# A change to a kernel

A Trainium2 kernel in raw Bass. Each change is traced through the code before it is run; then its result is given, and at the end why.

## The inputs

From the reference program:

~~~python
D_MODEL = 1024
BATCH = 1
SEQ = 1024
DEPTH = 1
HEAD_DIM = 64
N_Q_HEADS = 8
N_KV_HEADS = 2
GROUP = N_Q_HEADS // N_KV_HEADS
ATTN_WIDTH = N_Q_HEADS * HEAD_DIM
KV_WIDTH = N_KV_HEADS * HEAD_DIM
WINDOW = 128
BLOCK = 128
ROPE_THETA = 10000.0
LRU_WIDTH = D_MODEL // 2
LRU_HEADS = 8
LRU_BLOCK = LRU_WIDTH // LRU_HEADS
LRU_C = 8.0
CONV_WIDTH = 4
N_EXPERTS = 32
TOP_K = 4
D_EXPERT = D_MODEL
SWIGLU_LIMIT = 7.0
SWIGLU_ALPHA = 1.702
MOE_CHUNK = 128
NORM_EPS = 1e-6
NEG_INF = -1e30
IN_SPLITS = (ATTN_WIDTH, KV_WIDTH, KV_WIDTH, LRU_WIDTH, LRU_WIDTH, D_MODEL, D_MODEL)
IN_WIDTH = sum(IN_SPLITS)
kernel_name = "hybrid_swa_sink_rglru_moe_block"
_drawn_inputs = setup_inputs
def setup_inputs(seed: int = 0) -> dict:
    key = jax.random.key(seed)
    ks = jax.random.split(key, 24)
    f32 = jnp.float32
    nrm = lambda k, shape, scale: jax.random.normal(k, shape, f32) * scale
    a0 = jax.random.uniform(ks[9], (DEPTH, LRU_WIDTH), f32, 0.9, 0.999)
    s0 = a0 ** (1.0 / LRU_C)
    lru_lambda = jnp.log(s0) - jnp.log1p(-s0)
    return {
        "x": nrm(ks[0], (BATCH, SEQ, D_MODEL), 1.0),
        "positions": jnp.broadcast_to(jnp.arange(SEQ, dtype=jnp.int32), (BATCH, SEQ)),
        "norm_mix_g": 1.0 + nrm(ks[1], (DEPTH, D_MODEL), 0.02),
        "w_in": nrm(ks[2], (DEPTH, D_MODEL, IN_WIDTH), D_MODEL ** -0.5),
        "conv_w": nrm(ks[3], (DEPTH, CONV_WIDTH, LRU_WIDTH), CONV_WIDTH ** -0.5),
        "conv_b": nrm(ks[4], (DEPTH, LRU_WIDTH), 0.01),
        "w_rg": nrm(ks[5], (DEPTH, LRU_HEADS, LRU_BLOCK, LRU_BLOCK), LRU_BLOCK ** -0.5),
        "b_rg": nrm(ks[6], (DEPTH, LRU_WIDTH), 0.01),
        "w_ig": nrm(ks[7], (DEPTH, LRU_HEADS, LRU_BLOCK, LRU_BLOCK), LRU_BLOCK ** -0.5),
        "b_ig": nrm(ks[8], (DEPTH, LRU_WIDTH), 0.01),
        "lru_lambda": lru_lambda,
        "attn_sinks": nrm(ks[10], (DEPTH, N_Q_HEADS), 0.5),
        "w_attn_o": nrm(ks[11], (DEPTH, ATTN_WIDTH, D_MODEL), ATTN_WIDTH ** -0.5),
        "w_lru_o": nrm(ks[12], (DEPTH, LRU_WIDTH, D_MODEL), LRU_WIDTH ** -0.5),
        "w_out": nrm(ks[13], (DEPTH, D_MODEL, D_MODEL), D_MODEL ** -0.5),
        "norm_ffn_g": 1.0 + nrm(ks[14], (DEPTH, D_MODEL), 0.02),
        "w_router": nrm(ks[15], (DEPTH, D_MODEL, N_EXPERTS), D_MODEL ** -0.5),
        "b_router": nrm(ks[16], (DEPTH, N_EXPERTS), 0.01),
        "w_gate_up": nrm(ks[17], (DEPTH, N_EXPERTS, D_MODEL, 2 * D_EXPERT), D_MODEL ** -0.5),
        "b_gate_up": nrm(ks[18], (DEPTH, N_EXPERTS, 2 * D_EXPERT), 0.01),
        "w_down": nrm(ks[19], (DEPTH, N_EXPERTS, D_EXPERT, D_MODEL), D_EXPERT ** -0.5),
        "b_down": nrm(ks[20], (DEPTH, N_EXPERTS, D_MODEL), 0.01),
        "norm_final_g": 1.0 + nrm(ks[21], (D_MODEL,), 0.02),
    }
def setup_inputs(seed=0):
    import zlib
    import numpy as np
    out = dict(_drawn_inputs(seed))
    spreads = {}
    factors = {'b_rg': 22.093,
     'b_ig': 7.015,
     'attn_sinks': 8.0,
     'b_gate_up': 8.0,
     'b_down': 8.0,
     'norm_final_g': 7.556}
    for name, (base, spread) in spreads.items():
        noise = np.random.default_rng([zlib.crc32(name.encode()), seed]).standard_normal(out[name].shape)
        drawn = base * np.exp(spread * noise) if base else spread * noise
        out[name] = __import__('jax').numpy.asarray(drawn.astype(out[name].dtype))
    for name, factor in factors.items():
        out[name] = (out[name] * factor).astype(out[name].dtype)
    return out
~~~

## The kernel

This version passes the check below. Parts that the changes do not touch are left out, as marked.

~~~python
import concourse.bass as bass
from concourse import mybir
from contextlib import ExitStack
import math
SEQ, D = 1024, 1024
P = 128
NT = SEQ // P
KD = D // P
HALF = 512
N_Q, N_KV, HD = 8, 2, 64
GROUP = N_Q // N_KV
QW, KVW, LW = N_Q * HD, N_KV * HD, D // 2
LM = LW // P
CONV = 4
NE, TOPK = 32, 4
# ... lines 16 to 18 left out
NU = 6
SLOTS = 8
# ... lines 21 to 23 left out
UNIT = KD * HALF
SHIFT = 4
SUBS = 24
NBUF = 4
# ... lines 28 to 47 left out
def hybrid_decoder_block(nc, x, positions, norm_mix_g, w_in, conv_w, conv_b, w_rg, b_rg, w_ig, b_ig,
# ... lines 49 to 69 left out
    with ctx:
# ... lines 71 to 75 left out
        def sub_unit(n):
            if n < 16:
                return n // 4, 2 * (n % 4)
            return 4 + (n - 16) // 2 % 2, 4 * ((n - 16) // 4) + 2 * (n % 2)
# ... lines 80 to 94 left out
        w_hi = over("w_hi", [P, NBUF, 2 * HALF], at_ring, 2 * UNIT)
        w_lo = over("w_lo", [P, NBUF, 2 * HALF], at_ring, 3 * UNIT)
# ... lines 97 to 102 left out
        def f32r_view(name, slot_, shape):
            return nc.alloc_sbuf_tensor_at(name, [P] + shape, f32r, offset=at_ring + 4 * int(slot_ * UNIT))
# ... lines 105 to 122 left out
        merged = unit_view(region_m[:, 0:KD * SEQ], KD)
# ... lines 124 to 132 left out
        place = [ring[:, (i + SHIFT) % SLOTS * UNIT:((i + SHIFT) % SLOTS + 1) * UNIT] for i in range(NU)]
# ... lines 134 to 159 left out
        g_hi = [over(f"g_hi{n}", [P, 2 * P], at_m, 7 * SEQ + n * 2 * P)[:] for n in range(2)]
        o_hi, o_lo = pieces("o_hi", OBUF, HALF), pieces("o_lo", OBUF, HALF)
        ow_hi = pieces("ow_hi", 2 * GROUP, P)
        bstage = half_slot(4, 2)[:, 0:3 * D]
# ... lines 164 to 170 stand in the diff
        h2T, gffn = take(D), take(D)
        logit = take(NT * NE).rearrange("p (t e) -> p t e", t=NT)
# ... lines 173 to 191 left out
        mask_b = scratch(NE * NT // 2).bitcast(bf16).rearrange("p (t e) -> p t e", t=NT)
        oh4 = scratch(NT * TOPK * NE).rearrange("p (t k e) -> p t k e", t=NT, k=TOPK)
        at_slot = scratch(NT * NE).rearrange("p (t e) -> p t e", t=NT)
# ... lines 195 to 207 left out
        ones_b, tri_b = sb("ones_b", [P, P], bf16), sb("tri_b", [P, P], bf16)
        iota_e = sb("iota_e", [P, NE])
# ... lines 210 to 230 left out
        def bank(n, count=1):
            return psum[:, n * HALF:(n + count) * HALF]
# ... lines 233 to 251 left out
        gate_mm, sgate_done, merged_done = (sem(n) for n in ("gate_mm", "sgate_done", "merged_done"))
        gate_hi, gate_lo, o_hi_done, o_lo_done, ow_hi_done, o_mm = (
            sem(n) for n in ("gate_hi", "gate_lo", "o_hi_done", "o_lo_done", "ow_hi_done", "o_mm"))
        wo_hi_done, wo_lo_done, m_hi_done, m_lo_done = (sem(n) for n in ("wo_hi_done", "wo_lo_done", "m_hi_done", "m_lo_done"))
        columns_done, columns_mm = sem("columns_done"), sem("columns_mm")
        bias_in, bias_done, filled = sem("bias_in"), sem("bias_done"), sem("filled")
        wo_mm, x2_done, h2_done, h2T_mm, h2T_done, logit_mm, logit_done = (
            sem(n) for n in ("wo_mm", "x2_done", "h2_done", "h2T_mm", "h2T_done", "logit_mm", "logit_done"))
# ... lines 260 to 266 left out
        rank_read, rowsT_mm, rowsT_done, meta_in, tmeta_in, add_at_done = (
            sem(n) for n in ("rank_read", "rowsT_mm", "rowsT_done", "meta_in", "tmeta_in", "add_at_done"))
        rows_in, trows_in = sem("rows_in"), sem("trows_in")
        hi_done, lo_done, sub_mm, rows_lo_done, act_lo_done = (
            sem(n) for n in ("hi_done", "lo_done", "sub_mm", "rows_lo_done", "act_lo_done"))
# ... lines 272 to 292 left out
        def _(sp):
# ... lines 294 to 331 left out
            for j in range(2, KD):
                sp.wait_ge(gate_mm, KD * (j - 1))
                gates(j)
            sp.wait_ge(gate_mm, KD * KD - KD // 2)
            sp.dma_start(wo_sb[0], w_out_v[:, :, 0:HALF]).then_inc(wo_in[0], 16)
            sp.wait_ge(gate_mm, KD * KD)
            sp.dma_start(wo_sb[1], w_out_v[:, :, HALF:D]).then_inc(wo_in[1], 16)
            sp.wait_ge(o_mm, 16 * KD)
            def unit(i, e):
                col = (0, D, HALF, D + HALF, 0, HALF)[i]
                src = wgu_v if i < 4 else wdn_v
                s_ = src[:, e, :, col:col + HALF] if isinstance(e, int) else (
                    src[:, ds(e, 1), :, col:col + HALF].rearrange("p a k n -> p (a k) n"))
                sp.dma_start(wu[i], s_).then_inc(w_arrived[i], 16)
            sp.wait_ge(xb_in[0], 16)
# ... lines 347 to 352 stand in the diff
                sp.wait_ge(acc_out[q], 16 * (NT // 2))
                sp.wait_ge(h2_out[q], 16 * (NT // 2))
            for i in range(2):
                unit(i, 0)
            sp.wait_ge(rows_in, 16)
# ... lines 358 to 388 left out
        def _(pe):
            mm = nc.tensor.matmul
# ... lines 391 to 403 left out
            def branch(n):
# ... lines 405 to 408 left out
                if kind in ("r", "i"):
                    if kind == "r" and th == 0:
                        pe.wait_ge(conv_done, m + 1)
                    mm(bank(4 + n % 4), bd[:, "ri".index(kind), m, :], xc[:, m, toks], start=True, stop=True).then_inc(branch_mm, 1)
# ... lines 413 to 432 left out
            def project_kv(b, ks):
                if b >= 1 and ks[0] == 0:
                    pe.wait_ge(rope_k_done, b)
                    pe.wait_ge(v_done, b)
                toks = slice(b * P, (b + 1) * P)
                for k in ks:
                    if b == 0:
                        pe.wait_ge(in_lo_done, 2 * KD + k + 1)
                    h_, l_ = hT_hi[:, k, toks], hT_lo[:, k, toks]
                    last = three(bank(1)[:, 0:2 * KVW], h_, l_, wkv_hi[:, k, :], wkv_lo[:, k, :], k == 0, k == KD - 1)
                if ks[-1] == KD - 1:
                    last.then_inc(kv_mm, 1)
# ... lines 445 to 466 left out
            def scores(b):
                pe.wait_ge(qkT_done, 2 * (b + 1))
                if b >= 1:
                    pe.wait_ge(score_read, 2 * b)
                if b >= 2:
                    pe.wait_ge(oT_done, b - 1)
                keys = [(0, 2, b % 4)] if b % 4 < 3 else [(0, 1, 3), (1, 1, 0)]
                for h in range(GROUP):
                    for at_, width, slot_ in keys:
                        for g in range(N_KV):
                            rows = slice(64 * g, 64 * g + 64)
                            c = h * 2 * P + at_ * P
                            last = mm(bank(2 + 2 * g, 2)[:, c:c + width * P], qT[rows, h, :],
                                      kT[rows, slot_ * P:(slot_ + width) * P], start=True, stop=True)
                last.then_inc(score_mm, 1)
# ... lines 482 to 509 left out
            def gate_piece(n):
# ... lines 511 to 516 left out
                for q in range(2):
                    if j >= 1 and k == 0:
                        pe.wait_ge(sgate_done, 4 * j - 2 + 2 * q)
                    cols = slice(q * P, (q + 1) * P)
                    for th in range(2):
                        mm(gate_bank(th, q), hi[:, cols], hT_hi[:, k, th * HALF:(th + 1) * HALF], start=first, stop=False)
                    for th in range(2):
                        mm(gate_bank(th, q), hi[:, cols], hT_lo[:, k, th * HALF:(th + 1) * HALF], start=False, stop=False)
                    for th in range(2):
                        last = mm(gate_bank(th, q), lo[:, cols], hT_hi[:, k, th * HALF:(th + 1) * HALF], start=False, stop=final)
# ... lines 527 to 532 stand in the diff
                project_q(s, range(4, 6))
                if s >= 2:
# ... lines 535 to 549 stand in the diff
            gate_piece(1)
            gate_piece(2)
# ... lines 552 to 560 left out
            def out_pieces(j, lo_, hi_):
                for p_ in range(16 * j + lo_, 16 * j + hi_):
# ... lines 563 to 566 left out
                    if p_ == 16 * j and j >= 1:
                        pe.wait_ge(merged_done, 2 * j)
                    pe.wait_ge(o_lo_done, p_ + 1)
# ... lines 570 to 572 left out
            for j in range(KD):
# ... lines 574 to 577 left out
                done = LEAD
                for k in range(KD):
# ... lines 580 to 586 stand in the diff
                    pe.wait_ge(h2T_done, 2 * t - 1)
                for k in range(KD):
                    last = tr(bank(4, 2)[:, k * P:(k + 1) * P], h2[t % 2][:, k * P:(k + 1) * P], ident[:])
                last.then_inc(h2T_mm, 1)
            def router_mm(t):
# ... lines 592 to 594 left out
                for k in range(KD):
                    q = k % QUART
                    last = mm(bank(6)[NE * q:NE * (q + 1), 0:P], wrt[:, k, :], h2T[:, k * P:(k + 1) * P],
                              start=(k < QUART), stop=(k >= QUART))
                last.then_inc(logit_mm, 1)
            def router_sum(t):
                pe.wait_ge(h2T_done, 2 * t + 2)
                mm(bank(6)[:, P:P + NE], part, eq[:], start=True, stop=True).then_inc(logit_mm, 1)
            def rank(t):
                pe.wait_ge(mask_done, t + 1)
                if t >= 1:
                    pe.wait_ge(rank_read, t)
                for s in range(t + 1):
                    last = mm(bank(7)[:, 0:NE], (tri_b if s == t else ones_b)[:], mask_b[:, s, :],
                              start=(s == 0), stop=(s == t))
                last.then_inc(rank_mm, 1)
            for t in range(NT + 3):
# ... lines 612 to 630 stand in the diff
                if 2 <= t < NT + 2:
                    router_sum(t - 2)
# ... lines 633 to 647 left out
            def rows_turn():
                for k in range(KD):
                    last = tr(bank(6, 2)[:, k * P:(k + 1) * P], rows_g[:, k * P:(k + 1) * P], ident[:])
                last.then_inc(rowsT_mm, 1)
            pe.sem_inc(sub_mm, NBUF)
            pe.sem_inc(tgate_mm)
# ... lines 654 to 665 stand in the diff
            BIAS_COL = (0, D, HALF, D + HALF, 2 * D, 2 * D + HALF)
            with pe.Fori(0, MAXS // GROUP_STEPS) as group:
                with pe.If(group * GROUP_STEPS < total):
                    with pe.Fori(0, GROUP_STEPS) as nth:
                        j = group * (GROUP_STEPS) + nth
                        with pe.If(j < total):
# ... lines 672 to 675 left out
                            def piece(n):
                                i, k0 = sub_unit(n)
# ... lines 678 to 681 left out
                                pe.wait_ge(hi_done, j * SUBS + n + 1)
                                for q in range(2):
                                    ks = slice((k0 + q) * P, (k0 + q + 1) * P)
# ... lines 685 to 687 left out
                                pe.wait_ge(lo_done, j * SUBS + n + 1)
# ... lines 689 to 705 left out
                            for n in range(SUBS):
# ... lines 707 to 722 left out
                                if n == NEXT_ROWS_AT:
                                    with pe.If(more > 0):
                                        wait_reg(pe, rows_in, j * 16 + 32)
# ... lines 726 to 750 left out
        def _(act):
# ... lines 752 to 824 left out
            def gate_high(n):
# ... lines 826 to 828 left out
                if n >= 2:
                    act.wait_ge(gate_mm, n - 1)
                act.activation(g_hi[n % 2], g_sb[j % 2][:, k, :], ACT.Copy, scale=gmix[:, k:k + 1]).then_inc(gate_hi, 1)
            def qkT_out(b):
# ... lines 833 to 835 left out
                act.activation(qT, bank(6), ACT.Copy).then_inc(qkT_done, 1)
                act.activation(kT[:, (b + 1) % 4 * P:((b + 1) % 4 + 1) * P], bank(7)[:, 0:P], ACT.Copy).then_inc(qkT_done, 1)
            def pT_out(b, g):
# ... lines 839 to 841 left out
                act.activation(pT[g], bank(6, 2), ACT.Copy).then_inc(pT_done, 1)
# ... lines 843 to 850 left out
            def oT_out(b):
# ... lines 852 to 854 left out
                act.activation(oT[:, :, b * P:(b + 1) * P], value_bank(b).rearrange("p (h q) -> p h q", h=GROUP),
                               ACT.Copy).then_inc(oT_done, 1)
# ... lines 857 to 878 left out
            def weight_high(r):
# ... lines 880 to 884 left out
                act.activation(ow_hi[r % 8], (wao_sb, wlo_sb)[q][:, k, j * P:(j + 1) * P], ACT.Copy).then_inc(ow_hi_done, 1)
            def out_high(p_):
                r, th = p_ // 2, p_ % 2
                k, q = r // 2 % 4, r % 2
                if p_ == 0:
                    act.wait_ge(oT_done, NT)
                if p_ >= OBUF:
                    act.wait_ge(o_mm, p_ - OBUF + 1)
                act.activation(o_hi[p_ % OBUF], (oT, lruT)[q][:, k, th * HALF:(th + 1) * HALF], ACT.Copy).then_inc(o_hi_done, 1)
            def sigmoids(j):
                act.wait_ge(gate_mm, KD * (j + 1))
                if j >= 1:
                    act.wait_ge(merged_done, 2 * j)
                for q in range(2):
                    for th in range(2):
# ... lines 900 to 905 stand in the diff
            for r in range(1, 8):
                weight_high(r)
            for p_ in range(OBUF):
                out_high(p_)
            for j in range(KD):
                last = j == KD - 1
                if not last:
# ... lines 913 to 919 stand in the diff
                for p_ in range(4, 7):
                    out_high(16 * j + p_)
# ... lines 922 to 931 left out
            def h2T_out(t):
# ... lines 933 to 935 left out
                act.activation(h2T, bank(4, 2), ACT.Copy).then_inc(h2T_done, 1)
            def part_out(t):
                act.wait_ge(logit_mm, 2 * t + 1)
                act.activation(part, bank(6)[:, 0:P], ACT.Copy).then_inc(h2T_done, 1)
            def wo_high(q):
                half = q // 4
                if q % 4 == 0:
                    act.wait_ge(wo_in[half], 16)
                    act.wait_ge(gate_mm, (KD * KD - KD // 2, KD * KD)[half])
                cols = slice((q % 4) * D, (q % 4 + 1) * D)
# ... lines 946 to 963 stand in the diff
                if t >= 2:
                    part_out(t - 2)
                act.wait_ge(x2_done, t + 1)
# ... lines 967 to 969 left out
                act.activation(h2[t % 2], xb[t % 2], ACT.Square, accum_out=ssq[:, 1, t:t + 1]).then_inc(ssq_done, 1)
                act.wait_ge(ssq_done, NT + t + 1)
                act.activation(rms[:, 1, t:t + 1], ssq[:, 1, t:t + 1], ACT.Sqrt, bias=eps[:], scale=1.0 / D).then_inc(rms_done, 1)
                if t + 2 < NT:
# ... lines 974 to 986 stand in the diff
            def rowsT_out():
                act.activation(rows_hi[:], bank(6, 2), ACT.Copy).then_inc(rowsT_done, 1)
            def high(n, j):
                i, k0 = sub_unit(n)
                if k0 == 0:
                    wait_reg(act, w_arrived[i], j * 16 + 16)
                act.wait_ge(sub_mm, j * SUBS + n + 1)
                act.activation(w_hi[:, n % NBUF, :], place[i][:, k0 * HALF:(k0 + 2) * HALF], ACT.Copy).then_inc(hi_done, 1)
# ... lines 995 to 1003 left out
            with act.Fori(0, MAXS // GROUP_STEPS) as group:
                with act.If(group * GROUP_STEPS < total):
                    with act.Fori(0, GROUP_STEPS // 2) as nth:
                        pair = group * (GROUP_STEPS // 2) + nth
                        for u in range(2):
                            j = pair * 2 + u
                            with act.If(j < total):
# ... lines 1011 to 1014 left out
                                def actT_out(half):
                                    act.wait_ge(actT_mm, j * 2 + half + 1)
                                    act.activation(act_hi[:, half * HALF:(half + 1) * HALF], bank(2 * half), ACT.Copy).then_inc(actT_done, 1)
# ... lines 1018 to 1021 left out
                                for n in range(NBUF, SUBS):
# ... lines 1023 to 1031 left out
                                    if n == 17:
                                        with act.If(tail > 0):
                                            wait_reg(act, trowsT_mm, before + 1)
                                            act.activation(rowsT_tail, bank(7)[:, 0:KD * TAIL], ACT.Copy).then_inc(trowsT_done, 1)
# ... lines 1036 to 1039 left out
                                with act.If(tail > 0):
                                    wait_reg(act, tactT_mm, before + 1)
                                    act.activation(actT_tail, bank(3)[:, 0:2 * P], ACT.Copy).then_inc(tactT_done, 1)
# ... lines 1043 to 1067 left out
        def _(pool):
# ... lines 1069 to 1097 left out
            g.memset(ones_b[:], 1.0).then_inc(small_built, 1)
# ... lines 1099 to 1124 left out
            pool.wait_ge(merged_done, 2 * KD)
            g.dma_start(gffn, norm_ffn_g[0][None, :].to_broadcast([P, D])).then_inc(gffn_in, 16)
            for t in range(2):
                g.dma_start(xb[t], x_t[t]).then_inc(xb_in[t], 16)
# ... lines 1129 to 1134 left out
            def scatter(t):
                pool.wait_ge(slot_done, t + 1)
                for k in range(TOPK):
                    g.indirect_dma_start(out=slot_tab, out_offset=bass.IndirectOffsetOnAxis(ap=slot_i[:, t, k:k + 1], axis=0),
                                         in_=entry[:, t, k, :], in_offset=None, bounds_check=NE * SEQ - 1,
                                         oob_is_err=False).then_inc(scattered, 16)
            pool.wait_ge(entry_built, 3)
            pool.wait_ge(filled, 16 * (NE * SEQ // (P * FILL)))
            for t in range(NT):
                pool.wait_ge(x2_done, t + 1)
                g.dma_start(acc_t[t], xb[t % 2]).then_inc(acc_out[t % 2], 16)
                pool.wait_ge(h2_done, t + 1)
                g.dma_start(h2_t[t], h2[t % 2]).then_inc(h2_out[t % 2], 16)
# ... lines 1148 to 1156 stand in the diff
            chunks = slot_tab[0:NE * SEQ].rearrange("(c s) w -> c s w", s=P)
            quarters = slot_tab[P:].rearrange("(c s) w -> c s w", s=TAIL)
            def gather(u):
                g.indirect_dma_start(out=rows_g, out_offset=None, in_=h2_rows,
                                     in_offset=bass.IndirectOffsetOnAxis(ap=meta[:, u, 0:1], axis=0),
                                     bounds_check=SEQ - 1, oob_is_err=False).then_inc(rows_in, 16)
            def tail_rows(u, e, c):
                for q in range(QUART):
                    g.dma_start(meta_t[TAIL * q:TAIL * (q + 1), u, :],
                                quarters[ds(e * (SEQ // TAIL) + c * QUART, 1)].rearrange("a s w -> (a s) w")).then_inc(tmeta_in, 16)
            def tail_gather(u, nth):
                wait_reg(pool, tmeta_in, nth * (16 * QUART) + 16 * QUART)
                g.tensor_tensor(out=add_at[:, u:u + 1], in0=meta_t[:, u, 2:3], in1=quart[:], op=ALU.add).then_inc(add_at_done, 1)
                g.indirect_dma_start(out=rows_tg[0:TAIL], out_offset=None, in_=h2_rows,
                                     in_offset=bass.IndirectOffsetOnAxis(ap=meta_t[0:TAIL, u, 0:1], axis=0),
# ... lines 1172 to 1177 stand in the diff
            for half in (slice(0, HALF), slice(HALF, 3 * QC), slice(3 * QC, D)):
                signal = tadded if half.start == 3 * QC else added
# ... lines 1180 to 1187 left out
            with pool.Fori(0, MAXS // GROUP_STEPS) as group:
                with pool.If(group * GROUP_STEPS < total):
                    with pool.Fori(0, GROUP_STEPS // 2) as nth:
                        pair = group * (GROUP_STEPS // 2) + nth
                        for u in range(2):
                            j = pair * 2 + u
                            with pool.If(j < total):
# ... lines 1195 to 1198 left out
                                with pool.If(more > 0):
                                    g.dma_start(meta[:, 1 - u, :], chunks[ds(e_next * (SEQ // P) + c_next, 1)].rearrange("a s w -> (a s) w")).then_inc(meta_in, 16)
# ... lines 1201 to 1211 left out
                                g.indirect_dma_start(out=acc_rows, out_offset=bass.IndirectOffsetOnAxis(ap=meta[:, u, 0:1], axis=0),
                                                     in_=yrow[u], in_offset=None, bounds_check=SEQ - 1, oob_is_err=False,
                                                     compute_op=ALU.add).then_inc(added, 16)
                                with pool.If(tail > 0):
                                    wait_reg(pool, add_at_done, before + 1)
                                    wait_reg(pool, ty_done, before + 2)
                                    g.indirect_dma_start(out=acc_rows.rearrange("t (q c) -> (t q) c", q=QUART),
                                                         out_offset=bass.IndirectOffsetOnAxis(ap=add_at[:, u:u + 1], axis=0),
                                                         in_=yrow_t, in_offset=None, bounds_check=SEQ * QUART - 1, oob_is_err=False,
                                                         compute_op=ALU.add).then_inc(tadded, 16)
# ... lines 1222 to 1224 left out
        def _(dve):
# ... lines 1226 to 1238 left out
            def hT_low(t):
                dve.wait_ge(hT_hi_done, t + 1)
                v.tensor_tensor(out=hT_lo[:, :, t * P:(t + 1) * P], in0=bank(2 * (t % 2), 2).rearrange("p (k n) -> p k n", k=KD),
                                in1=hT_hi[:, :, t * P:(t + 1) * P].bitcast(f32), op=ALU.subtract).then_inc(hT_lo_done, 1)
            in_at = [0]
            def in_low(dst, src, hi):
                for k in range(KD):
                    in_at[0] += 1
                    dve.wait_ge(in_hi_done, in_at[0])
                    v.scalar_tensor_tensor(out=dst[:, k, :], in0=src[:, k, :], scalar=gmix[:, k:k + 1], in1=hi[:, k, :].bitcast(f32),
                                           op0=ALU.mult, op1=ALU.subtract).then_inc(in_lo_done, 1)
# ... lines 1250 to 1329 left out
            def rope(b, heads, mm_done, rope_done):
# ... lines 1331 to 1343 left out
                v.tensor_tensor(out=qk[:, heads, 32:64], in0=pa, in1=pb, op=ALU.add).then_inc(rope_done, 1)
            def rope_q(b):
                rope(b, slice(0, N_Q), q_mm, rope_q_done)
            def rope_kv(b):
                rope(b, slice(N_Q, N_Q + N_KV), kv_mm, rope_k_done)
                v.tensor_copy(vrow[:, (b + 1) % 4, :], bank(1)[:, KVW:2 * KVW]).then_inc(v_done, 1)
            def score_scale(b, g):
# ... lines 1351 to 1353 left out
                v.scalar_tensor_tensor(out=prob_of(b, g), in0=bank(2 + 2 * g, 2).rearrange("p (h k) -> p h k", h=GROUP),
                                       scalar=HD ** -0.5, in1=bc((mask[:] if b else mask_first)[:, None, :], [P, GROUP, 2 * P]),
                                       op0=ALU.mult, op1=ALU.add).then_inc(score_read, 1)
            def score_max(b, g):
# ... lines 1358 to 1362 left out
                v.tensor_tensor(out=esink[:, hs], in0=sink[:, hs], in1=negm[:, hs], op=ALU.add).then_inc(negm_done, 1)
# ... lines 1364 to 1370 left out
            def gate_low(n):
                j, k = n // KD, n % KD
                dve.wait_ge(gate_hi, n + 1)
                v.scalar_tensor_tensor(out=g_lo[j % 2][:, k, :], in0=g_sb[j % 2][:, k, :], scalar=gmix[:, k:k + 1],
                                       in1=g_hi[n % 2].bitcast(f32), op0=ALU.mult, op1=ALU.subtract).then_inc(gate_lo, 1)
            def wo_low(q):
                half, cols = q // 4, slice((q % 4) * D, (q % 4 + 1) * D)
                dve.wait_ge(wo_hi_done, q + 1)
                v.tensor_tensor(out=wo_lo[half][:, cols], in0=wo_sb[half].rearrange("p k n -> p (k n)")[:, cols],
                                in1=wo_hi[half][:, cols].bitcast(f32), op=ALU.subtract).then_inc(wo_lo_done, 1)
# ... lines 1381 to 1386 left out
            def out_low(p_):
                r, th = p_ // 2, p_ % 2
                k, q = r // 2 % 4, r % 2
                dve.wait_ge(o_hi_done, p_ + 1)
                v.tensor_tensor(out=o_lo[p_ % OBUF], in0=(oT, lruT)[q][:, k, th * HALF:(th + 1) * HALF],
                                in1=o_hi[p_ % OBUF].bitcast(f32), op=ALU.subtract).then_inc(o_lo_done, 1)
            def bias_part(j):
                if j == 0:
                    dve.wait_ge(bias_in, 96)
                    then(v.tensor_scalar(bstage[0:96, D:2 * D], bstage[0:96, D:2 * D], 1.0, None, ALU.add))
                    then(v.tensor_copy(bias3[0:96, :], bstage[0:96, :]))
                if j in (1, 2):
                    cols = slice(3 * HALF * (j - 1), 3 * HALF * j)
                    then(v.tensor_tensor(out=bstage[0:96, cols], in0=bstage[0:96, cols], in1=bias3[0:96, cols], op=ALU.subtract))
                if j in (3, 4):
                    rows = slice(32 * (j - 2), 32 * (j - 1))
                    then(v.tensor_copy(bias3[rows, :], bstage[rows, :]))
                if j in (5, 6):
                    cols = slice(3 * HALF * (j - 5), 3 * HALF * (j - 4))
                    v.tensor_tensor(out=bstage[64:96, cols], in0=bstage[64:96, cols], in1=bias3[64:96, cols],
                                    op=ALU.subtract).then_inc(bias_done, 1)
            rope_kv(0)
# ... lines 1409 to 1414 stand in the diff
                    rope_q(s)
                score_scale(b, 0)
                score_scale(b, 1)
                if s == NT:
# ... lines 1419 to 1425 stand in the diff
                    gate_low(2)
                normalise(b, 0)
# ... lines 1428 to 1433 left out
            def merge(j, th):
                dve.wait_ge(o_mm, 16 * j + 12 + th + 1)
                dve.wait_ge(sgate_done, 4 * j + 4)
                mg = merged[:, j, th * HALF:(th + 1) * HALF]
                v.tensor_tensor(out=mg, in0=sgate[th][0], in1=bank((6 + 2 * th) % 8), op=ALU.mult)
# ... lines 1439 to 1444 stand in the diff
            for r in range(1, 8):
                weight_low(r)
            for p_ in range(OBUF):
                out_low(p_)
            for j in range(KD):
                last = j == KD - 1
                if not last:
# ... lines 1452 to 1463 stand in the diff
                    out_low(16 * j + p_)
                weight_low(8 * (j + 1))
# ... lines 1466 to 1478 left out
            def top(t):
                dve.wait_ge(logit_mm, 2 * t + 2)
                v.tensor_tensor(out=logit[:, t, :], in0=bank(6)[:, P:P + NE], in1=brt[:], op=ALU.add).then_inc(logit_done, 1)
                dve.wait_ge(logit_done, t + 1)
                then(v.max(top_v[:, t, :], logit[:, t, :]))
                v.tensor_tensor(out=gate4[:, t, :], in0=top_v[:, t, 0:TOPK], in1=bc(top_v[:, t, 0:1], [P, TOPK]),
                                op=ALU.subtract).then_inc(gexp_in, 1)
                then(v.max_index(top_i[:, t, :], top_v[:, t, :], logit[:, t, :]))
                then(v.tensor_copy(top_f[:, t, :], top_i[:, t, :]))
                then(v.tensor_tensor(out=oh4[:, t], in0=bc(iota_e[:, None, :], [P, TOPK, NE]),
                                     in1=bc(top_f[:, t, 0:TOPK, None], [P, TOPK, NE]), op=ALU.is_equal))
                with nc.allow_low_precision(reason="zeros and ones"):
                    v.tensor_reduce(out=mask_b[:, t, :], in_=oh4[:, t].rearrange("p k e -> p e k"), axis=AX,
                                    op=ALU.max).then_inc(mask_done, 1)
            def place_rows(t):
                dve.wait_ge(gexp_done, t + 1)
                then(v.reciprocal(gsum[:, t:t + 1], gsum[:, t:t + 1]))
                if t == 0:
                    dve.wait_ge(entry_built, 3)
                v.tensor_tensor(out=entry[:, t, :, 1].bitcast(f32), in0=gate4[:, t, :], in1=bc(gsum[:, t:t + 1], [P, TOPK]), op=ALU.mult)
                dve.wait_ge(rank_mm, t + 1)
                v.scalar_tensor_tensor(out=at_slot[:, t, :], in0=iota_e[:], scalar=float(SEQ), in1=bank(7)[:, 0:NE],
                                       op0=ALU.mult, op1=ALU.add).then_inc(rank_read, 1)
                dve.wait_ge(rank_read, t + 1)
                then(v.tensor_tensor(out=oh4[:, t], in0=oh4[:, t], in1=bc(at_slot[:, t, None, :], [P, TOPK, NE]), op=ALU.mult))
                then(v.tensor_reduce(out=slot_f[:, t, :], in_=oh4[:, t], axis=AX, op=ALU.add))
                v.tensor_copy(slot_i[:, t, :], slot_f[:, t, :]).then_inc(slot_done, 1)
            def first_rows(lo, hi):
                ts = slice(lo, hi)
                n = hi - lo
                v.tensor_reduce(out=first_at[:, ts], in_=slot_f[:, ts, :], axis=AX, op=ALU.min)
                then(v.scalar_tensor_tensor(out=first_w[:, ts, :], in0=slot_f[:, ts, :], scalar=float(SEQ),
                                            in1=entry[:, ts, :, 1].bitcast(f32), op0=ALU.is_lt, op1=ALU.mult))
                v.tensor_reduce(out=first_row[:, ts, 1:2], in_=first_w[:, ts, :], axis=AX, op=ALU.add)
# ... lines 1513 to 1530 stand in the diff
                v.scalar_tensor_tensor(out=h2[t % 2], in0=xb[t % 2], scalar=rinv[:, 1, t:t + 1], in1=gffn,
                                       op0=ALU.mult, op1=ALU.mult).then_inc(h2_done, 1)
                if t + 2 < NT:
# ... lines 1534 to 1548 stand in the diff
            first_rows(NT - 2, NT)
            dve.wait_ge(count_mm, 2)
            v.tensor_scalar(meta[:, 0, 0:1], bank(5)[:, 0:1], float(FAR), None, ALU.add)
# ... lines 1552 to 1571 left out
            then(v.tensor_reduce(out=tab_c[:, 2:3], in_=begun, axis=AX, op=ALU.add))
            then(v.scalar_tensor_tensor(out=tab_c[:, 2:3], in0=tab_c[:, 1:2], scalar=-float(P), in1=tab_c[:, 2:3],
                                        op0=ALU.mult, op1=ALU.add))
            then(v.tensor_scalar(oh_c[:, 0:1], tab_c[:, 2:3], float(P), None, ALU.is_gt))
            then(v.scalar_tensor_tensor(out=tab_c[:, 2:3], in0=tab_c[:, 2:3], scalar=float(P + TAIL), in1=oh_c[:, 0:1],
# ... lines 1577 to 1582 stand in the diff
            later, now = slice(1, NJ), slice(0, MAXS + 1)
            then(v.memset(zero, 0.0))
            then(v.tensor_tensor_scan(upto, short, zero, 0.0, ALU.add, ALU.add))
            then(v.tensor_tensor(out=upto, in0=upto, in1=short, op=ALU.subtract))
# ... lines 1587 to 1589 left out
            for part, unit_ in ((short, 65536.0), (expert, 131072.0)):
                then(v.scalar_tensor_tensor(out=word[:, now], in0=part[:, later], scalar=unit_, in1=word[:, now],
                                            op0=ALU.mult, op1=ALU.add))
            then(v.tensor_copy(ends[:], cinc[:, NE - 1:NE]))
            v.tensor_copy(step_table[0:1], word).then_inc(table_done, 1)
            dve.wait_ge(table_done, 1)
# ... lines 1596 to 1613 stand in the diff
                    with dve.Fori(0, GROUP_STEPS // 2) as nth:
                        pair = group * (GROUP_STEPS // 2) + nth
                        for u in range(2):
                            j = pair * 2 + u
                            with dve.If(j < total):
# ... lines 1619 to 1636 left out
                                def actT_low(half):
                                    dve.wait_ge(actT_done, j * 2 + half + 1)
                                    v.tensor_tensor(out=act_lo[:, half * HALF:(half + 1) * HALF], in0=bank(2 * half),
                                                    in1=act_hi[:, half * HALF:(half + 1) * HALF].bitcast(f32),
                                                    op=ALU.subtract).then_inc(act_lo_done, 1)
# ... lines 1642 to 1657 left out
                                with dve.If(more > 0):
                                    dve.wait_ge(rowsT_done, j + 2)
                                    rows_low()
                                    dve.wait_ge(sub_mm, j * SUBS + NBUF + TAIL_ACT_AT + 1)
# ... lines 1662 to 1686 left out
    half = HD // 2
# ... lines 1688 to 1695 left out
~~~

## The check

Each version is built for the chip and then run in the instruction-level simulator with its race detector on. The run must end, and the outputs must be finite and agree with the reference within bounds. A version can fail by a data race, a semaphore race, a deadlock, NaN or inf, wrong values, a read of memory that it has not written, or a refusal by the build. The simulator fills memory that was never written with NaN and refuses most reads of bytes that still belong to an earlier tile.

## Change 1, to the kernel above

~~~diff
--- before.py
+++ after.py
@@ -164,7 +164,12 @@
         wo_lo = [over(f"wo_lo{q}", [P, UNIT], at_ring, (4 + q) * UNIT) for q in range(2)]
         wo_hi = [over(f"wo_hi{q}", [P, UNIT], at_ring, (6 + q) * UNIT) for q in range(2)]
         m_hi = [over(f"m_hi{q}", [P, KD, P], at_s, 1536 + q * D) for q in range(2)]
+        m_first = f32r_view("m_first", 1, [KD, P])
         m_lo = over("m_lo", [P, KD, SEQ], at_m, 0)
+        def high_of(t):
+            return m_first if t == 0 else m_hi[t % 2]
+        def out_banks(t):
+            return 2 * ((t + 1) % 2)
         at[0] = 0
         xb = [take(D), take(D)]
         h2 = [take(D), take(D)]
@@ -347,6 +352,7 @@
             sp.wait_ge(xb_in[1], 16)
             sp.wait_ge(gffn_in, 16)
             unit(4, 0)
+            sp.wait_ge(wo_mm, 1)
             unit(5, 0)
             sp.wait_ge(wo_mm, NT)
             for q in range(2):
@@ -527,6 +533,7 @@
                 last.then_inc(gate_mm, 1)
             project_kv(0, range(KD))
             project_q(0, range(KD))
+            project_kv(1, range(KD))
             for s in range(1, NT):
                 project_q(s, range(0, 4))
                 turn_qk(s - 1)
@@ -535,15 +542,14 @@
                     turn_prob(s - 2, 0)
                 project_q(s, range(6, KD))
                 scores(s - 1)
-                project_kv(s, range(0, 4))
                 if s >= 2:
+                    project_kv(s, range(0, 4))
                     turn_prob(s - 2, 1)
-                project_kv(s, range(4, KD))
-                if s >= 2:
+                    project_kv(s, range(4, KD))
                     values(s - 2)
             turn_qk(NT - 1)
+            scores(NT - 1)
             turn_prob(NT - 2, 0)
-            scores(NT - 1)
             turn_prob(NT - 2, 1)
             gate_piece(0)
             values(NT - 2)
@@ -580,7 +586,7 @@
                     gate_piece((j + 1) * KD + k)
                     out_pieces(j, done, done + PER_GATE[k])
                     done += PER_GATE[k]
-            pe.wait_ge(merged_done, 2 * KD)
+            pe.wait_ge(sgate_done, 4 * KD)
             def router_T(t):
                 pe.wait_ge(h2_done, t + 1)
                 if t >= 1:
@@ -612,19 +618,23 @@
                 if t < NT:
                     if t >= 2:
                         pe.wait_ge(x2_done, t - 1)
-                    pe.wait_ge(m_lo_done, t + 1)
+                    if t == 1:
+                        pe.wait_ge(merged_done, 2 * KD)
+                    pe.wait_ge(m_lo_done, t + 2 if t else 1)
                     for half in range(2):
                         if half == 1 and t >= 2:
                             router_mm(t - 2)
                         for k in range(KD):
                             if t == 0 and k % 2 == 0:
                                 pe.wait_ge(wo_lo_done, half * 4 + k // 2 + 1)
+                            if t == 0 and half == 0 and k == KD - 1:
+                                pe.wait_ge(m_lo_done, 2)
                             left = m_lo[:, k, t * P:(t + 1) * P]
                             right = slice(k * HALF, (k + 1) * HALF)
-                            acc = bank(2 * (t % 2) + half)
-                            mm(acc, m_hi[t % 2][:, k, :], wo_hi[half][:, right], start=(k == 0), stop=False)
+                            acc = bank(out_banks(t) + half)
+                            mm(acc, high_of(t)[:, k, :], wo_hi[half][:, right], start=(k == 0), stop=False)
                             mm(acc, left, wo_hi[half][:, right], start=False, stop=False)
-                            last = mm(acc, m_hi[t % 2][:, k, :], wo_lo[half][:, right], start=False, stop=(k == KD - 1))
+                            last = mm(acc, high_of(t)[:, k, :], wo_lo[half][:, right], start=False, stop=(k == KD - 1))
                     last.then_inc(wo_mm, 1)
                 if NT <= t < NT + 2:
                     router_mm(t - 2)
@@ -654,12 +664,12 @@
             pe.sem_inc(tup_mm)
             pe.sem_inc(tdown_mm)
             pe.wait_ge(slot_done, NT)
-            pe.wait_ge(rows_in, 16)
-            rows_turn()
             pe.wait_ge(columns_done, 1)
             for q in range(4):
                 last = tr(bank(0)[0:1, q * P:(q + 1) * P], tab_c[:, q:q + 1], ident[:])
             last.then_inc(columns_mm, 1)
+            pe.wait_ge(rows_in, 16)
+            rows_turn()
             pe.wait_ge(table_done, 1)
             total = pe.value_load(ends[0:1, 0:1], min_val=1, max_val=MAXS)
             pe.wait_ge(bias_done, 3)
@@ -900,6 +910,10 @@
                         act.activation(sgate[th][q], bank(2 + 2 * th + q), ACT.Sigmoid).then_inc(sgate_done, 1)
                         if q == 0 and th == 0:
                             out_high(16 * j + 3)
+            def merged_high_first(ks):
+                act.wait_ge(gate_mm, KD * KD)
+                act.wait_ge(merged_done, 2 * KD - 2 if ks.start == 0 else 2 * KD - 1)
+                act.activation(m_first[:, ks, :], merged[:, ks, 0:P], ACT.Copy).then_inc(m_hi_done, 1)
             gate_high(6)
             weight_high(0)
             gate_high(7)
@@ -913,7 +927,10 @@
                     gate_high((j + 1) * KD)
                 sigmoids(j)
                 if last:
-                    for p_ in range(4, 16):
+                    out_high(16 * j + 4)
+                    out_high(16 * j + 5)
+                    merged_high_first(slice(0, KD - 1))
+                    for p_ in range(6, 16):
                         out_high(16 * j + p_)
                     break
                 gate_high((j + 1) * KD + 1)
@@ -946,18 +963,20 @@
                 act.activation(wo_hi[half][:, cols], wo_sb[half].rearrange("p k n -> p (k n)")[:, cols],
                                ACT.Copy).then_inc(wo_hi_done, 1)
             def merged_high(t):
-                if t % 4 == 0:
-                    act.wait_ge(merged_done, 2 * KD - 1 + t // 4)
-                if t >= 2:
+                if t == 1:
+                    act.wait_ge(o_lo_done, 16 * KD)
+                if t == 4:
+                    act.wait_ge(merged_done, 2 * KD)
+                if t >= 3:
                     act.wait_ge(wo_mm, t - 1)
                 act.activation(m_hi[t % 2][:], merged[:, :, t * P:(t + 1) * P], ACT.Copy).then_inc(m_hi_done, 1)
             def gate_exp(t):
                 act.wait_ge(gexp_in, t + 1)
                 act.activation(gate4[:, t, :], gate4[:, t, :], ACT.Exp, accum_out=gsum[:, t:t + 1]).then_inc(gexp_done, 1)
-            wo_high(0)
-            wo_high(1)
-            merged_high(0)
-            for q in range(2, 8):
+            for q in range(4):
+                wo_high(q)
+            merged_high_first(slice(KD - 1, KD))
+            for q in range(4, 8):
                 wo_high(q)
             merged_high(1)
             for t in range(NT):
@@ -974,13 +993,15 @@
                     merged_high(t + 2)
                 if t >= 1:
                     h2T_out(t - 1)
-                if t >= 3:
+                if 3 <= t < NT - 2:
                     gate_exp(t - 3)
             part_out(NT - 2)
+            for t in range(NT - 5, NT - 2):
+                gate_exp(t)
             h2T_out(NT - 1)
             part_out(NT - 1)
-            for t in range(NT - 3, NT):
-                gate_exp(t)
+            gate_exp(NT - 2)
+            gate_exp(NT - 1)
             act.wait_ge(bias_done, 2)
             act.activation(bias3[64:96, :], bstage[64:96, :], ACT.Copy).then_inc(bias_done, 1)
             act.wait_ge(bias_done, 3)
@@ -1148,9 +1169,10 @@
                 if t + 2 < NT:
                     pool.wait_ge(acc_out[t % 2], 16 * (t // 2 + 1))
                     g.dma_start(xb[t % 2], x_t[t + 2]).then_inc(xb_in[t % 2], 16)
-                if t >= 3:
+                if 3 <= t < NT - 2:
                     scatter(t - 3)
-            scatter(NT - 3)
+            scatter(NT - 5)
+            scatter(NT - 4)
             for q in range(2):
                 pool.wait_ge(acc_out[q], 16 * (NT // 2))
                 pool.wait_ge(h2_out[q], 16 * (NT // 2))
@@ -1172,6 +1194,7 @@
                                      bounds_check=SEQ - 1, oob_is_err=False).then_inc(trows_in, 16)
             pool.wait_ge(first_meta, 1)
             gather(0)
+            scatter(NT - 3)
             scatter(NT - 2)
             scatter(NT - 1)
             pool.wait_ge(scattered, 16 * NT * TOPK)
@@ -1409,6 +1432,7 @@
             rope_q(0)
             lru_out(0)
             lru_out(1)
+            rope_kv(1)
             for s in range(1, NT + 1):
                 b = s - 1
                 if s < NT:
@@ -1419,7 +1443,7 @@
                     gate_low(0)
                     gate_low(1)
                 score_max(b, 0)
-                if s < NT:
+                if 2 <= s < NT:
                     rope_kv(s)
                 score_max(b, 1)
                 if s == NT:
@@ -1439,6 +1463,10 @@
                 dve.wait_ge(o_mm, 16 * j + 14 + th + 1)
                 then(v.tensor_tensor(out=sgate[th][1], in0=sgate[th][1], in1=bank((7 + 2 * th) % 8), op=ALU.mult))
                 v.tensor_tensor(out=mg, in0=mg, in1=sgate[th][1], op=ALU.add).then_inc(merged_done, 1)
+            def merged_low_first(ks):
+                dve.wait_ge(m_hi_done, 1 if ks.start == 0 else 2)
+                v.tensor_tensor(out=m_lo[:, ks, 0:P], in0=merged[:, ks, 0:P], in1=m_first[:, ks, :].bitcast(f32),
+                                op=ALU.subtract).then_inc(m_lo_done, 1)
             gate_low(6)
             weight_low(0)
             gate_low(7)
@@ -1452,12 +1480,17 @@
                     gate_low((j + 1) * KD)
                 out_low(16 * j + 3)
                 if last:
-                    for p_ in range(4, 16):
+                    out_low(16 * j + 4)
+                    out_low(16 * j + 5)
+                    merged_low_first(slice(0, KD - 1))
+                    for p_ in range(6, 16):
                         out_low(16 * j + p_)
                     wo_low(0)
                     wo_low(1)
                     merge(j, 0)
-                    merge(j, 1)
+                    merged_low_first(slice(KD - 1, KD))
+                    wo_low(2)
+                    wo_low(3)
                     break
                 gate_low((j + 1) * KD + 1)
                 for p_ in range(4, 7):
@@ -1513,18 +1546,18 @@
                 v.tensor_tensor(out=first_hot[:, ts, :], in0=bc(iota_s[:, None, :], [P, n, P]),
                                 in1=bc(first_at[:, ts, None], [P, n, P]), op=ALU.is_equal).then_inc(first_built, 1)
             def merged_low(t):
-                dve.wait_ge(m_hi_done, t + 1)
+                dve.wait_ge(m_hi_done, t + 2)
                 v.tensor_tensor(out=m_lo[:, :, t * P:(t + 1) * P], in0=merged[:, :, t * P:(t + 1) * P],
                                 in1=m_hi[t % 2][:].bitcast(f32), op=ALU.subtract).then_inc(m_lo_done, 1)
-            merged_low(0)
-            for q in range(2, 8):
+            for q in range(4, 8):
                 wo_low(q)
+            merge(KD - 1, 1)
             merged_low(1)
             dve.wait_ge(gffn_in, 16)
             for t in range(NT):
                 dve.wait_ge(wo_mm, t + 1)
                 dve.wait_ge(xb_in[t % 2], 16 * (t // 2 + 1))
-                v.tensor_tensor(out=xb[t % 2], in0=bank(2 * (t % 2), 2), in1=xb[t % 2], op=ALU.add).then_inc(x2_done, 1)
+                v.tensor_tensor(out=xb[t % 2], in0=bank(out_banks(t), 2), in1=xb[t % 2], op=ALU.add).then_inc(x2_done, 1)
                 dve.wait_ge(rms_done, NT + t + 1)
                 v.reciprocal(rinv[:, 1, t:t + 1], rms[:, 1, t:t + 1]).then_inc(rinv_done, 1)
                 dve.wait_ge(rinv_done, NT + t + 1)
@@ -1534,15 +1567,16 @@
                     merged_low(t + 2)
                 if t >= 2:
                     top(t - 2)
-                if t >= 3:
+                if 3 <= t < NT - 2:
                     place_rows(t - 3)
-                if t >= 1:
-                    bias_part(t - 1)
+                if t < NT - 1:
+                    bias_part(t)
             top(NT - 2)
-            place_rows(NT - 3)
+            for t in range(NT - 5, NT - 2):
+                place_rows(t)
+            top(NT - 1)
             v.tensor_scalar(first_row[:, :, 0], iota_t[:], iota_p, float(-FAR), ALU.add, ALU.add)
             first_rows(0, NT - 2)
-            top(NT - 1)
             place_rows(NT - 2)
             place_rows(NT - 1)
             dve.wait_ge(slot_done, NT)
@@ -1577,6 +1611,12 @@
                                         op0=ALU.is_le, op1=ALU.mult))
             then(v.tensor_tensor(out=tab_c[:, 3:4], in0=cinc[:, NE - 1:NE], in1=iota_p, op=ALU.subtract))
             v.tensor_scalar(tab_c[:, 3:4], tab_c[:, 3:4], 2.0, None, ALU.is_ge).then_inc(columns_done, 1)
+            def low(n, j):
+                i, k0 = sub_unit(n)
+                dve.wait_ge(hi_done, j * SUBS + n + 1)
+                v.tensor_tensor(out=w_lo[:, n % NBUF, :], in0=place[i][:, k0 * HALF:(k0 + 2) * HALF],
+                                in1=w_hi[:, n % NBUF, :].bitcast(f32), op=ALU.subtract).then_inc(lo_done, 1)
+            low(0, 0)
             dve.wait_ge(columns_mm, 1)
             then(v.tensor_copy(tab_f[:, 0:4, :], bank(0)[0:1, 0:4 * P].rearrange("p (q j) -> p q j", q=4)[:, :, 0:NJ]))
             expert, chunk, short, again, zero, upto, word = (tab_f[:, q, :] for q in range(7))
@@ -1596,18 +1636,13 @@
             total = dve.value_load(ends[0:1, 0:1], min_val=1, max_val=MAXS)
             def selector(e):
                 v.tensor_copy(sel_cur[0:96, :], eq[0:96, ds(e, 1)].to_broadcast([96, P])).then_inc(sel_ready, 1)
-            def low(n, j):
-                i, k0 = sub_unit(n)
-                dve.wait_ge(hi_done, j * SUBS + n + 1)
-                v.tensor_tensor(out=w_lo[:, n % NBUF, :], in0=place[i][:, k0 * HALF:(k0 + 2) * HALF],
-                                in1=w_hi[:, n % NBUF, :].bitcast(f32), op=ALU.subtract).then_inc(lo_done, 1)
             def rows_low():
                 v.tensor_tensor(out=rows_lo[:], in0=bank(6, 2), in1=rows_hi[:].bitcast(f32),
                                 op=ALU.subtract).then_inc(rows_lo_done, 1)
             selector(0)
             dve.wait_ge(rowsT_done, 1)
             rows_low()
-            for n in range(NBUF):
+            for n in range(1, NBUF):
                 low(n, 0)
             with dve.Fori(0, MAXS // GROUP_STEPS) as group:
                 with dve.If(group * GROUP_STEPS < total):
~~~

### Trace

1. The hunks in order.
- Names: `m_first` is a [P,8,128] f32r view at ring slot 1. `high_of` and `out_banks` choose the stationary operand and PSUM banks for each `t`.
- SP: `wo_mm >= 1` before `unit(5, 0)`.
- PE attention: `project_kv(1)` moves ahead of the loop, and `scores(NT-1)` ahead of `turn_prob(NT-2, 0)`.
- PE output projection: waits `sgate_done` 32 rather than `merged_done` 16. Tile 0 uses banks 2,3 and tile 1 uses banks 0,1. `m_lo_done` targets shift.
- PE later: `rows_turn` moves behind the column transposes.
- ACT: `merged_high_first` twice, `merged_high` waits, `wo_high` order, `gate_exp(t-3)` only for 3 <= t < 6.
- Pool: `scatter` reordered.
- DVE: `rope_kv(1)` early, `merged_low_first` twice, `merge(7,1)` later, `place_rows(t-3)` only for 3 <= t < 6, `bias_part` one trip earlier, `low(0,0)` before `columns_mm`.

2. Does `m_first` meet the unit loads? `place[i]` is slot (i+4)%8, so units 4 and 5 land in slots 0 and 1. `m_first` is 1024 elements of slot 1. Its readers are DVE `merged_low_first` and the tile 0 matmuls. Those matmuls wait `m_lo_done` 2, so `wo_mm` 1 covers both readers, and SP waits for it before `unit(5, 0)`. What held slot 1 earlier is in left-out lines; the code waits `gate_mm` 64 there.

3. Counts of `m_hi_done`: the two first halves give 1 and 2, and `merged_high(1)` gives 3. `merged_low(1)` waits t+2 = 3, and `merged_low(7)` waits 9, the total. `m_lo_done` is 1, 2, then 3 for tile 1, which PE awaits as t+2. For tile 0, PE starts k=0..6 at 1 and awaits 2 at k=7. These agree.

4. Is `merged` complete when read? `merged_done` 14 means j=0..6 in both halves, which is what `ks` 0..6 needs. Value 15 is `merge(7,0)`, giving k=7, tokens 0..511. Tiles 1..3 lie in those tokens, and tile 4 waits 16. `m_lo` shares offset `at_m` 0 with `merged`, but the first low piece writes only k=0..6, tokens 0..127, while `merge(7, th)` writes only k=7. Nothing is lost.

5. Reuse of `m_hi`: `merged_high(3)` waits `wo_mm` 2, the end of tile 1, the last user of `m_hi[1]`. `merged_high(2)` has no earlier user of `m_hi[0]` in this phase, since tile 0 uses `m_first`. For `t=7`, `wo_mm` 6 is the end of tile 5, as required.

6. PSUM collisions: at tile 0 PE may run beside `merge(7,1)`, which reads banks (6+2)%8 = 0 and (7+2)%8 = 1; `merge(7,0)` reads 6 and 7. Tile 0 writes 2,3, which held gate sums read by the sigmoids; `sgate_done` 32 closes those. Tile 1 writes 0,1 after `merged_done` 16. The PSUM page of the Trainium skill says two engines in one bank and quadrant collide; these pairs use separate banks. DVE reads `bank(out_banks(t), 2)`, matching the writer, and `x2_done` t-1 guards reuse.

7. Could the merge section block? DVE stops in `merged_low_first(0..6)` for `m_hi_done` 1, which ACT gives after `out_high(16*7+5)`. DVE later does `merge(7,0)`, ACT passes `wo_high(0..3)` and meets 15, then DVE meets `m_hi_done` 2. No cycle here.

8. Attention: `project_kv(1)` waits `rope_k_done` 1 and `v_done` 1, both from `rope_kv(0)`. But `rope_kv(1)` now writes the K heads of `qk` with `kv_mm` 2 no longer implying that `turn_qk(0)` has read block 0. Whether `rope` waits for that transpose sits in left-out lines 1331 to 1343. It stays open.

9. `scores(7)` waits `qkT_done` 16, `score_read` 14 and `oT_done` 6. `values(5)` is issued at s=7 and b=6 is scaled by then. The indexing in `prob_of` is left out, so that part also stays open.

10. Next the router tail. DVE formerly ran `place_rows(3)` at t=6 and `place_rows(4)` at t=7. Now t=3,4,5 run `place_rows(0..2)`, t=6 and t=7 run none, and after the loop come `top(NT - 2)`, then `place_rows(3)`, `(4)`, `(5)`. ACT mirrors it: `gate_exp(3..5)` after `part_out(6)`. Does PE depend on `place_rows(3)` earlier?

11. PE `rank(t)` holds `if t >= 1: pe.wait_ge(rank_read, t)`. Only `place_rows` increments `rank_read`, once each. So `rank(3)` needs 3, met by `place_rows(2)`, while `rank(4)` needs 4, i.e. `place_rows(3)`.

12. At which PE trip is `rank(4)`? The call is in lines 633 to 647, left out and unchanged. The printed lines bound it. DVE in the passing code waits `rank_mm` 1 inside trip t=3, before the `x2_done` increments of later trips that PE trips need, so the ranks are issued inside `for t in range(NT + 3)`. The last trip is 10 and `rank(7)` must fit, so a constant offset is at most 3. `mask_done` for `top(t-2)` makes it exactly the natural `rank(t-3)`. Then `rank(4)` is at trip 7 or sooner.

13. What does `top(6)` need? `dve.wait_ge(logit_mm, 14)`. Each tile gives two increments, `router_mm` and `router_sum`. PE trip 7 issues `router_mm(5)` and `router_sum(5)`, reaching 12. Trip 8 issues `router_mm(6)` and `router_sum(6)`, reaching 13 and 14.

14. The values together: PE at trip 7 stands in `rank(4)` for `rank_read >= 4` with the count at 3. DVE, past its loop, stands in `top(6)` for `logit_mm >= 14` with the count at 12. `place_rows(3)`, the only source of the fourth `rank_read`, is behind `top(6)` on DVE; `router_sum(6)` is behind `rank(4)` on PE. Each queue issues in order, so neither moves. ACT waits in `part_out(6)` for `logit_mm` 13 and cannot help. Before the change, `place_rows(3)` at t=6 preceded `top(6)`.

15. Remaining places. Scatters cover 0,1,2, then 3,4, then 5,6,7: eight in all. `low(0,0)` waits `hi_done` 1 before DVE makes `table_done`; ACT's order is in left-out lines 995 to 1003, so a second cycle cannot be excluded. `rows_turn` after `columns_mm` depends on nothing behind it. `bias_part(0..6)` keeps all seven parts.

16. Weighing: the cycle between `rank(4)` and `top(6)` holds on every schedule, given a constant-offset rank call in the PE loop, which the trip count and the passing order of DVE both indicate. The `qk` overwrite is only possible, resting on hidden waits, though it would be met earlier in time. The forecast is a hang in the router phase.

Verdict before the run: it deadlocks (chance of passing: 17 in 100).

### Result

The version deadlocked.

~~~text
DeadlockException: Deadlock detected!
simulate(): machine quiescent with 35 timeline(s) still parked — deadlock:
  core 0 I-170: parked on SemWait { wait: SyncWait { sync_type: semaphore, id: 218, ant_name: Some("rows_in"), wait_mode: sem_ge_imm, wait_value: Some(16), wait_reg: None }, receive_overhead_ns: 0 }
  core 0 I-3648: parked on SemWait { wait: SyncWait { sync_type: semaphore, id: 212, ant_name: Some("rank_read"), wait_mode: sem_ge_imm, wait_value: Some(4), wait_reg: None }, receive_overhead_ns: 29 }
  core 0 I-5306: parked on SemWait { wait: SyncWait { sync_type: semaphore, id: 186, ant_name: Some("logit_mm"), wait_mode: sem_ge_imm, wait_value: Some(13), wait_reg: None }, receive_overhead_ns: 8 }
[cut]
~~~

## Trying a fix

Steps 10 to 14 found this fault: `rank_read` 4 in the message is `rank(4)` on PE, and `logit_mm` 13 is `part_out(6)` on ACT. DVE's wait in `top(6)` is not in the cut text. `place_rows(3)` must precede `top(6)`, and `gate_exp(3)` must precede `part_out(6)`, because `place_rows(3)` waits `gexp_done` 4.

~~~diff
--- before.py
+++ after.py
@@ -996,6 +996,7 @@
                 if 3 <= t < NT - 2:
                     gate_exp(t - 3)
+            gate_exp(NT - 5)
             part_out(NT - 2)
-            for t in range(NT - 5, NT - 2):
+            for t in range(NT - 4, NT - 2):
                 gate_exp(t)
             h2T_out(NT - 1)
@@ -1572,6 +1573,7 @@
                 if t < NT - 1:
                     bias_part(t)
+            place_rows(NT - 5)
             top(NT - 2)
-            for t in range(NT - 5, NT - 2):
+            for t in range(NT - 4, NT - 2):
                 place_rows(t)
             top(NT - 1)
~~~

`place_rows(3)` needs `rank_mm` 4 and `gexp_done` 4, neither behind `top(6)` now. Its `rank_read` 4 frees `rank(4)`, so `router_mm(6)` and `router_sum(6)` follow; `place_rows(4)` then frees `rank(5)` before `top(7)`. Each count keeps its total. What weighs against passing is the tail the hang hid: `low(0, 0)` waits `hi_done` 1 before `table_done`, with ACT's order left out, and writes `w_lo` earlier, over ring bytes whose previous use is not all printed. Chance of passing: 72 in 100.

The patched version passed the check.

The passing run bears out the cycle and the new order, in the simulator and not on a chip. It is a cure: every wait and count stays. It gives up part of the deferral, for tile 3 only. The two "must precede" clauses hold only while `rank(4)`, with its `pe.wait_ge(rank_read, t)`, stands ahead of `router_mm(6)` on PE; by the printed waits a `rank(4)` placed behind `router_sum(6)` would break this cycle too, but that was not run. The run tested both hunks together, so neither is proven alone.

## Why change 1 failed

The rule comes from the code: the sole producer of an awaited count must not sit behind a wait that the waiter has yet to feed. Before the change, `place_rows(3)` ran inside DVE's loop and `gate_exp(3)` inside ACT's, both ahead of the tile 6 waits. A chip would hang too, since these semaphore waits are the program's own and each engine runs one instruction stream.

The trace in hindsight. The forecast was right, and steps 11, 13 and 14 decide the case. Step 12 placed `rank(4)` by inference from left-out lines: the "constant offset" was a guess, and `mask_done` does not fix it at 3, since it would also allow `rank(t - 2)`. The result bears the placing out: ACT had passed `part_out(5)`, which needs `router_mm(5)` of trip 7, and `router_mm(6)` of trip 8 never completed, so PE stood in trip 7. The doubts in steps 8 and 9 (`qk`, `prob_of`) and in step 15 (`low(0,0)` before `columns_mm`) rest on left-out lines. The patched version keeps those edits and passed, so the check found no fault there.

To carry over. When a consumer block is moved later on one engine, find every semaphore it increments, and check whether another engine needs that count before it can feed, directly or through further engines, a wait that now stands ahead of the block.
